# A change to a kernel

A Trainium2 kernel in raw Bass. Each change is traced through the code before it is run; then its result is given, and at the end why.

## The inputs

From the reference program:

~~~python
D_MODEL = 1024
BATCH = 1
SEQ = 256
DEPTH = 2
MIX_W = D_MODEL // 4
N_BRANCH = 4
CHUNK = 64
EPS = 1e-6
ROPE_BASE = 10000.0
CONV_K = 4
RET_HEADS = 4
RET_DK = MIX_W // RET_HEADS
RET_DV = MIX_W // RET_HEADS
SSD_HEADS = 4
SSD_P = MIX_W // SSD_HEADS
SSD_N = 128
SSD_GROUPS = 2
SSD_CONV_CH = MIX_W + 2 * SSD_GROUPS * SSD_N
GLA_HEADS = 4
GLA_DK = MIX_W // (2 * GLA_HEADS)
GLA_DV = MIX_W // GLA_HEADS
GLA_RANK = 16
GLA_TAU = 16.0
ML_HEADS = 4
ML_DK = MIX_W // ML_HEADS
ML_DV = MIX_W // ML_HEADS
D_FF = 2816
N_EXPERTS = 8
TOP_K = 2
EXPERT_FF = 2816
IN_SIZES = (
    MIX_W, MIX_W, MIX_W, MIX_W,
    MIX_W, SSD_CONV_CH, SSD_HEADS,
    GLA_HEADS * GLA_DK, GLA_HEADS * GLA_DK, MIX_W, MIX_W, GLA_RANK,
    2 * MIX_W, MIX_W, MIX_W, ML_HEADS, ML_HEADS,
    N_BRANCH * D_MODEL,
)
IN_COLS = sum(IN_SIZES)
MIX_WIDTH = D_MODEL
ATTN_WIDTH = MIX_WIDTH // 2
POOL_WIDTH = MIX_WIDTH - ATTN_WIDTH
HEAD_DIM = 64
N_HEADS = ATTN_WIDTH // HEAD_DIM
N_KV_HEADS = 2
def setup_inputs(seed=0):
    out = dict(first_inputs(seed))
    for name, value in second_inputs(seed + 1).items():
        if name != "x":
            out[name + "_2"] = value
    return out
def setup_inputs(seed=0):
    import zlib
    import numpy as np
    out = dict(_drawn_inputs(seed))
    spreads = {}
    factors = {'ret_norm_g': 7.205,
     'ssd_conv_b': 3.326,
     'ssd_norm_g': 4.197,
     'gla_b_alpha': 3.688,
     'gla_norm_g': 4.197,
     'ml_conv_b': 4.495,
     'ml_b_i': 64.0,
     'ml_norm_g': 8.0,
     'ffn_norm_g': 2.792,
     'b_in_2': 4.612,
     'g_pre_mix_2': 3.868,
     'g_post_mix_2': 4.072,
     'g_pre_ffn_2': 3.47,
     'g_post_ffn_2': 4.366}
    for name, (base, spread) in spreads.items():
        noise = np.random.default_rng([zlib.crc32(name.encode()), seed]).standard_normal(out[name].shape)
        drawn = base * np.exp(spread * noise) if base else spread * noise
        out[name] = jnp.asarray(drawn.astype(out[name].dtype))
    for name, factor in factors.items():
        out[name] = (out[name] * factor).astype(out[name].dtype)
    return out
~~~

## The kernel

This version passes the check below. Parts that the changes do not touch are left out, as marked.

~~~python
from contextlib import ExitStack
import numpy as np
import concourse.bass as bass
from concourse import mybir
F32 = mybir.dt.float32
I32 = mybir.dt.int32
U8 = mybir.dt.uint8
F32R = mybir.dt.float32r
ALU = mybir.AluOpType
ACT = mybir.ActivationFunctionType
AXX = mybir.AxisListType.X
P = 128
T = 256
NT = T // P
# ... lines 15 to 17 left out
MIX = D // 4
NB = 4
NH = 4
HD = MIX // NH
# ... lines 22 to 26 left out
BANK = 512
# ... lines 28 to 35 left out
QH, KVH = 8, 2
# ... lines 37 to 39 left out
COLS = {}
# ... lines 41 to 46 left out
PIECE = 2048
# ... lines 48 to 55 left out
class Board:
# ... lines 57 to 60 left out
    def sem(self, name):
# ... lines 62 to 68 left out
class Engine:
# ... lines 70 to 74 left out
    def wait_ge(self, *names):
        for name in names:
            if name is None or self.board.joined(name):
                continue
            key = self.board.found(name)
            if self.split_piece is not None and not self.splitting:
                self.reach = max(self.reach, self.board.need.get(key, 0))
                self.split()
            if self.idle and key not in self.board.at:
                continue
            self.past(*self.board.at[key])
# ... lines 86 to 95 left out
    def past(self, sem, value):
        if self.passed.get(sem, 0) < value:
            self.passed[sem] = value
            self.unit.wait_ge(self.board.sem(sem), value)
    def own(self):
        if self.last is not None:
            self.past(*self.last)
    def then_inc(self, instruction, *names, sem=None, by=1):
        part = "" if sem else self.board.part
        sem = sem or part + self.done
        self.counts[sem] = self.counts.get(sem, 0) + by
        instruction.then_inc(self.board.sem(sem), by)
        for name in names:
            value = sem, self.counts[sem]
            assert self.board.at.setdefault((part, name), value) == value, (part, name)
            self.board.need[part, name] = max(self.reach, self.board.need.get((part, name), 0))
        if by == 1:
            self.last = (sem, self.counts[sem])
        return instruction
    def bank(self, name):
        return self.board.bank_of[self.board.part, name]
# ... lines 117 to 121 left out
class Tensor(Engine):
# ... lines 123 to 126 left out
    def take(self, name, ring="all"):
        rings = {"all": range(7), "modulation": range(7, 8), "low": range(4), "high": range(4, 8), "pair": range(2), "middle": range(2, 6),
                 "top": range(6, 8), "spare": range(4, 7)}
        i = self.turn.get(ring, 0)
        self.turn[ring] = i + 1
        b = rings[ring][i % len(rings[ring])]
        if b in self.held:
            self.wait_ge(("free", self.held[b]))
        self.held[b] = name
        self.board.bank_of[self.board.part, name] = self.banks[b]
        return self.banks[b]
    def look_ahead(self):
        pieces, first = self.board.in_ring, (self.unread or [self.taken])[0]
        here, oldest = bisect_left(pieces, self.taken), bisect_left(pieces, first)
        behind = pieces[here:min(here + self.ahead, oldest + NSPLIT)]
        self.reach = max([self.reach] + [p + 1 for p in behind if p < first + NRAW])
    def then_inc(self, instruction, *names, **how):
        for name in names:
            if name[0] == "read" and name[1] in self.unread:
                self.unread.remove(name[1])
                self.look_ahead()
        return super().then_inc(instruction, *names, **how)
# ... lines 149 to 153 left out
def program(nc, a, out):
    with ExitStack() as ctx:
        def sb(stage, name, n, dt=F32):
            return stage.enter_context(nc.sbuf_tensor(name, [P, n], dt))[:, :]
        tok3 = lambda ap: ap.rearrange("p (t n) -> p t n", t=NT)
        heads = lambda ap: ap.rearrange("p (t h n) -> p t h n", t=NT, h=NH)
        tiles = lambda ap: ap.rearrange("p (c t) -> p c t", t=T)
        rep = lambda ap, n: ap.unsqueeze(1).broadcast_to([P, n, ap.shape[-1]])
# ... lines 162 to 177 left out
        bank8 = ctx.enter_context(nc.psum_tensor("bank", [P, 8 * BANK], F32))
# ... lines 179 to 187 left out
        def const(name):
            o, n = CONST[name]
            return cst[:, o:o + n]
        def col(name, l, i=0, n=1, rows=P):
            o = COLUMN[(name, l)] + i
            return cols[0:rows, o:o + n]
# ... lines 194 to 244 left out
        fg = sb(stage, "final_gain", D)
        inner = ExitStack()
        hf32 = sb(inner, "router_tokens", KD * T)
        idx = inner.enter_context(nc.sbuf_tensor("idx", [P, NT * NE], mybir.dt.uint32))
# ... lines 249 to 252 left out
        pick, put = sb(way, "pick", NT * NE * P, F32R), sb(way, "put", NE * T, F32R)
        pick4 = pick.rearrange("p (t e n) -> p t e n", t=NT, e=NE)
        put3 = put.rearrange("p (e t) -> p e t", e=NE)
        gathered = [tuple(sb(way, f"slots_{z}{i}", KD * 2 * P, F32R).rearrange("p (k n) -> p k n", k=KD)
                          for z in ("hi", "lo")) for i in range(2)]
        out_hi, out_lo = sb(way, "outputs_hi", D, F32R), sb(way, "outputs_lo", D, F32R)
        ff_mem["sparse"] = ff_memory(way, "moe_sparse", 1)
        way.close()
        inner.close()
        xhi, xlo = tok3(hThi), tok3(hTlo)
        router3 = tiles(hf32)
        mod = sb(stage, "mod", MOD)
        m3 = mod.rearrange("p (s d) -> p s d", s=6)
        attention = ExitStack()
        tables_in = sb(attention, "attention_tables", a["poolm"].shape[1])
        poolm, rot2 = tables_in[:, 0:4 * SC], tables_in[:, 4 * SC:4 * SC + P]
# ... lines 269 to 278 stand in the diff
        attended = [both_attended[:, half_of(i)] for i in range(2)]
        by_head = lambda ap: ap.rearrange("p (h n) -> p h n", h=QH)
# ... lines 281 to 287 stand in the diff
        inner.close()
        inner = ExitStack()
        beside = sb(inner, "hi_beside", PIECE, F32R), sb(inner, "lo_beside", PIECE, F32R)
        inner.close()
        attention.close()
        stage.close()
        def chunk_rows(w, k0, nk, c0, n):
            return w[k0 * P:(k0 + nk) * P, c0:c0 + n].rearrange("(k p) n -> p k n", p=P)
        def half_piece(w, k0, c0):
            return PIECE, [(lambda ap: ap.rearrange("p (k n) -> p k n", k=4), chunk_rows(w, k0, 4, c0, BANK))]
# ... lines 298 to 321 left out
        full = lambda parts, n=2 * P: [z[:, 0:KD * n].rearrange("p (k n) -> p k n", k=KD) for z in parts]
# ... lines 323 to 354 left out
        def tensor_program(t):
            mm, transpose = t.unit.matmul, t.unit.transpose
            def group(dst, pairs, start=True, stop=True):
                for i, (l_, r_) in enumerate(pairs):
                    m = mm(dst, l_, r_, start=start and i == 0, stop=stop and i == len(pairs) - 1)
                    if i < len(pairs) - 1:
                        continue
                return m
            def product(dst, quads, start=True, stop=True):
                return group(dst, [z for (lh, ll), (rh, rl) in quads for z in ((lh, rh), (lh, rl), (ll, rh))], start, stop)
# ... lines 365 to 381 left out
            def transposes(bank, blocks):
                for j, block in enumerate(blocks):
                    m = transpose(bank[:, j * P:(j + 1) * P], block, ident)
                return m
# ... lines 386 to 393 left out
            def stat_tokens(k, tt):
                return hi3[:, k, pick_tokens(tt)], lo3[:, k, pick_tokens(tt)]
            def project_tokens(name, w, c0, stage, halves=range(2), ring="all"):
                for half in halves:
                    read, parts = piece(name, half_piece(w, 4 * half, c0))
                    for tt in range(NT):
                        token_product(name, parts, stage, half, tt, ring, *([read] if tt == NT - 1 else []))
            def project_by_tokens(name, w, c0, stage, ahead=lambda tt, half: None):
                both = []
                for tt in range(NT):
                    for half in range(2):
# ... lines 405 to 407 left out
                        read, parts = both[half]
# ... lines 409 to 416 left out
            def project_features(w, c, stage, bank, at):
                for tt in range(NT):
                    t.wait_ge(("hT", stage, tt))
                return product(bank[:, at:at + T], [((w[0][:, k, c:c + P], w[1][:, k, c:c + P]), (hi3[:, k, :], lo3[:, k, :]))
                                                    for k in range(KD)])
            def two_features(name, w, c0, stage, lo_on="V"):
                read, parts = piece(name, full_piece(w, c0), lo_on)
# ... lines 424 to 426 left out
                t.then_inc(m, ("full", name), read)
            def modulation_piece(l, c, k):
                bank = t.take(("mod", l, c), "modulation") if k == 0 else t.bank(("mod", l, c))
                t.wait_ge("c_ready")
                read, w = piece(("d", l, c, k), wide_piece(a["ada_w"][l], k, c * PIECE), None)
# ... lines 432 to 434 left out
                t.then_inc(m, read, *([("full", ("mod", l, c))] if k == KD - 1 else []))
# ... lines 436 to 449 left out
            def normed_features(l, b, ring="all"):
                t.wait_ge(("normed", l, b))
                bank = t.take(("yT", l, b), ring)
                t.then_inc(transposes(bank, [tok3(obuf)[:, tt, c * P:(c + 1) * P] for c in range(2) for tt in range(NT)]),
# ... lines 454 to 471 left out
            def mixer_step(l, step):
                w, here = a["w_in"][l], (l, "mix")
                kind, _, n = step.partition(".")
                if step == "z":
                    read, parts = piece(("z", l), strips_piece(w, [(COLS[z], 32) for z in ("sdt", "ga", "mi", "mf")]))
                    bank = t.take(("z", l))
                    t.then_inc(project_features(full(parts, P), 0, here, bank, 0), ("full", ("z", l)), read)
                elif step == "alpha":
# ... lines 480 to 483 left out
                    t.then_inc(group(bank[:, 0:T], [(cols[0:16, at:at + P], gate_feat[0:16, :])]), ("full", ("alpha", l)))
# ... lines 485 to 497 left out
                elif step == "p1.3":
                    read, parts = piece(("p1z", l), full_piece(w, COLS["sz"]))
                    wf = full(parts)
                    for tt in range(NT):
                        bank = t.take(("p1z", l, tt))
                        m = product(bank[:, 0:MIX], [(stat_tokens(k, tt), (wf[0][:, k, :], wf[1][:, k, :])) for k in range(KD)])
                        t.then_inc(m, ("full", ("p1z", l, tt)), *([read] if tt else []))
# ... lines 505 to 522 left out
                elif kind[0] == "g" and kind[1] != "l":
# ... lines 524 to 528 left out
                    read, parts = held[name]
# ... lines 530 to 543 left out
            def merge(l, b, tokens):
# ... lines 545 to 547 left out
                read, parts = held[name]
                w, yp = pairs_of(parts), [tiles(z) for z in y_parts[b % 2]]
                t.wait_ge(("y", l, b))
                for tt in tokens:
                    for hf in range(2):
# ... lines 553 to 557 left out
                        t.then_inc(m, ("full", ("a", l, b, tt, hf)), *([read, ("y_read", l, b)] if tt and hf else []))
            def retention(l, n):
                if n == 1:
                    for i in range(2):
# ... lines 562 to 564 left out
                        t.then_inc(group(bank[:, :], [(const("rot"), rot_raw[:, 2 * i * T:2 * (i + 1) * T])]),
# ... lines 566 to 619 left out
            def feed_forward(tag, key, nt, nets, tokens, ready, ring_up, ring_y, between, first_features=None, last_features=None):
# ... lines 621 to 657 left out
                for i in range(len(todo) + 2):
# ... lines 659 to 666 left out
                    elif i < len(todo):
                        for half in range(2):
                            read, parts = up_weights(i, half)
# ... lines 670 to 673 left out
                    if i >= 2:
# ... lines 675 to 678 left out
                        if nt == 1 or i < len(todo):
                            read, parts = down_weights(i - 2)
# ... lines 681 to 698 left out
            def experts_router(l):
# ... lines 700 to 713 left out
                t.then_inc(group(bank[0:1, 2 * NE:3 * NE], [(const("ones")[:, 0:1], taken8[:, 0:NE]),
# ... lines 715 to 722 left out
            def sparse_experts(l):
# ... lines 724 to 736 left out
                def scatter(e, tt):
                    t.wait_ge(("put_ready", e // 2))
                    for hf in range(2):
                        t.wait_ge(("outputs", e, hf))
                        bank = t.take(("back", e, tt, hf), "middle" if e == NE - 1 else "top")
                        m = group(bank[:, :], [(put3[:, e, pick_tokens(tt)], z[:, half_of(hf)]) for z in (out_hi, out_lo)])
# ... lines 743 to 753 left out
                    gather(0, k)
                t.ahead = AHEAD
                feed_forward("sparse", ("moe",), 1, nets_of(l), tokens, lambda e, tt, k: ("slots_ready", e // 2, k), "middle", "pair", between)
                for step in behind_chunks:
                    run(step)
            def second_mixer(l, here):
                w = a["w_in2"][l]
                def rotate(i):
# ... lines 762 to 773 stand in the diff
                        bank = t.take(("q2", l, i, j))
# ... lines 775 to 797 stand in the diff
                rotate(0)
                next(second)
                def head_scores(tt, h4):
                    nk = (tt + 1) * P
                    t.wait_ge(("qrot", l, h4), ("qrot", l, 2))
                    for odd in range(2):
                        bank = t.take(("att", l, tt, h4, odd))
                        rows = slice(odd * HD, (odd + 1) * HD)
                        for j in range(2):
                            m = mm(bank[:, j * T:j * T + nk], qrot3[rows, 2 * h4 + j, pick_tokens(tt)],
                                   qrot3[rows, 4 + (h4 ^ odd), 0:nk], start=True, stop=True)
                        t.then_inc(m, ("full", ("att", l, tt, h4, odd)))
                def pooled_sums(pair):
                    bank = t.take(("pool", l, pair))
                    t.wait_ge(("u", l))
                    for g_ in (2 * pair, 2 * pair + 1):
                        gs, at = slice(g_ * P, (g_ + 1) * P), (g_ % 2) * T
                        group(bank[:, at:at + P], [(ut3[:, 0, gs], pm3[:, g_, 0:P])])
                        m = group(bank[:, at + P:at + T], [(ut3[:, 0, gs], pm3[:, g_, P:T]), (ut3[:, 1, gs], pm3[:, g_, T:SC])])
                    t.then_inc(m, ("full", ("pool", l, pair)))
                def pooled_mix(pair):
                    bank = t.take(("poolw", l, pair))
                    t.wait_ge(("pooled", l, pair))
                    for g_ in (2 * pair, 2 * pair + 1):
# ... lines 822 to 877 left out
                read, parts = out_piece(0, 1)
# ... lines 879 to 886 left out
                for tt in range(NT):
                    for i, (hf, half) in enumerate(rest):
                        if tt == 0:
                            three.append(out_piece(hf, half))
                        read, parts = three[i]
# ... lines 892 to 942 left out
        def split_high(s, p):
# ... lines 944 to 952 left out
            s.then_inc(s.unit.activation(split_slots(p)[0][:, 0:n], slot_of_ring(raw, p, NRAW)[:, 0:n], ACT.Copy),
                       ("hi", p), sem="weights_hi")
        def split_low(e, p, sem):
# ... lines 956 to 958 left out
            e.then_inc(e.unit.tensor_tensor(lo[:, 0:n], slot_of_ring(raw, p, NRAW)[:, 0:n], hi[:, 0:n].bitcast(F32), ALU.subtract),
                       ("lo", p), sem=sem)
# ... lines 961 to 966 left out
        def two_ways(e, sparse, dense):
            start = e.state()
            def way(part, steps):
# ... lines 970 to 978 left out
                e.unit.sem_inc(board.sem(e.done + "_way_end"), 1)
# ... lines 980 to 1003 left out
        def scalar_program(s):
            act, load = s.unit.activation, s.unit.dma_start
# ... lines 1006 to 1022 left out
            def modulation_row(l, c):
# ... lines 1024 to 1028 left out
                s.then_inc(load(mod_raw[l:l + 1, c * PIECE:(c + 1) * PIECE], mod_row), ("row_out", l, c), sem="modulation_row_out", by=16)
                row_of_chunk[0] = "row_out", l, c
            def collect_modulation(l):
# ... lines 1032 to 1034 left out
                for i, src in enumerate((mod_raw[l], a["ada_b"][l], a["mod_gain"][l])):
                    s.then_inc(load(v3[:, i, :], rows48(src)), *([("mod_rows", l)] if i == 2 else []), sem="modulation_rows_in", by=16)
            def store_modulation(l):
                s.wait_ge(("mod_made", l))
                s.then_inc(load(mod_ready[l].rearrange("(r n) -> r n", n=P), mrow[0:MOD // P, 0:P]), ("mod_out", l),
                           sem="modulation_out", by=16)
            def load_shift_and_scale(l, half):
                c0 = 3 * half * D
                s.then_inc(load(mod[:, c0:c0 + 2 * D], mod_ready[l:l + 1, c0:c0 + 2 * D].broadcast_to([P, 2 * D])), ("mod_in", l, half),
                           sem=f"shift_in_{half}", by=16)
            def load_gate(l, half):
                c0 = (3 * half + 2) * D
                s.then_inc(load(mod[:, c0:c0 + D], mod_ready[l:l + 1, c0:c0 + D].broadcast_to([P, D])), ("gate_in", l, half),
                           sem=f"gate_in_{half}", by=16)
# ... lines 1049 to 1055 stand in the diff
                s.then_inc(load(rows_t, a["rows1"][l:l + 1, :].broadcast_to([P, 4 * MIX + NH])), ("row_parameters", l),
                           sem="row_parameters_in", by=16)
            def side(name, bank, dst, c0, tt):
                s.then_inc(act(tok3(dst)[:, tt], bank[:, c0:c0 + MIX], ACT.Tanh, scale=0.5), ("side_tanh", name, tt))
            def conv_in(l, name, bank_name, pad3, conv3, i):
                s.wait_ge(("full", bank_name), (name + "_padded", l))
                s.then_inc(act(pad3[:, 2 * i:2 * i + 2, PAD:], tiles(s.bank(bank_name)[:, :]), ACT.Copy), ("free", bank_name))
                s.own()
                for c in (2 * i, 2 * i + 1):
                    s.then_inc(act(conv3[:, c, :], pad3[:, c, 0:T], ACT.Identity, scale=col(name + "_w", l, c),
                                   bias=col(name + "_b", l, c)), (name + "_first", l, c))
# ... lines 1067 to 1080 left out
            def head_outputs(l, name):
                for tt in range(NT):
                    s.wait_ge(("full", ((name, l), tt)))
                    s.then_inc(act(tok3(obuf)[:, tt], s.bank(((name, l), tt))[:, 0:MIX], ACT.Copy), ("free", ((name, l), tt)),
# ... lines 1085 to 1088 left out
            def mixer_step(l, step):
# ... lines 1090 to 1097 left out
                elif step == "rows1":
                    s.then_inc(act(aneg[0:NH, :], col("a_log", l, rows=NH), ACT.Exp), ("aneg", l))
# ... lines 1100 to 1103 left out
                elif step in ("p0.0", "p0.1"):
                    i = int(n)
                    s.wait_ge(("full", ("p0", l, i)))
                    s.then_inc(act(tiles(rot_raw)[:, 2 * i:2 * i + 2, :], tiles(s.bank(("p0", l, i))[:, :]), ACT.Copy),
                               ("rot_raw", l, i), ("free", ("p0", l, i)))
                elif step == "p0.2":
                    for tt in range(NT):
                        s.wait_ge(("full", (("p0v", l), tt)))
                        bank = s.bank((("p0v", l), tt))
                        s.then_inc(act(tok3(rv)[:, tt], bank[:, 0:MIX], ACT.Copy), *([("rv", l)] if tt else []))
# ... lines 1114 to 1123 left out
                elif step == "p2.2":
                    for tt in range(NT):
                        s.wait_ge(("full", (("p2v", l), tt)))
                        bank = s.bank((("p2v", l), tt))
                        s.then_inc(act(mva4[:, tt, :, 0:HD], bank[:, 0:MIX].rearrange("p (h n) -> p h n", h=NH), ACT.Copy),
                                   *([("mva", l)] if tt else []))
                        s.then_inc(act(tok3(mo)[:, tt], bank[:, MIX:2 * MIX], ACT.Tanh, scale=0.5), ("free", (("p2v", l), tt)),
# ... lines 1131 to 1136 left out
                elif step == "p3.1":
                    for tt in range(NT):
                        s.wait_ge(("full", (("p3v", l), tt)))
                        bank = s.bank((("p3v", l), tt))
                        s.then_inc(act(tok3(gv)[:, tt], bank[:, 0:MIX], ACT.Copy), *([("gv", l)] if tt else []))
# ... lines 1142 to 1146 left out
                elif kind[0] == "g" and kind[1] != "l" and n[1] == "b":
                    b, hf = int(kind[1]), int(n[0])
                    s.wait_ge(("merged", l, b - 2) if b >= 2 else None)
                    for tt in range(NT):
                        name = ("g", l, b, hf), tt
                        s.wait_ge(("full", name))
                        s.then_inc(act(tok3(gate_t[b % 2])[:, tt, half_of(hf)], s.bank(name)[:, :], ACT.Tanh, scale=0.5),
# ... lines 1154 to 1202 left out
            def sparse_experts(l):
# ... lines 1204 to 1209 left out
                def run(step):
                    if step is not None and step[0] == "put":
                        pair = step[1]
                        s.wait_ge(("full", ("put", pair)))
                        s.then_inc(act(put3[:, 2 * pair:2 * pair + 2, :], tiles(s.bank(("put", pair))[:, :]), ACT.Copy),
# ... lines 1215 to 1262 left out
            def second_mixer(l):
# ... lines 1264 to 1272 left out
                for g_ in range(4):
                    s.wait_ge(("full", ("poolw", l, g_ // 2)))
                    s.then_inc(act(hi3[:, 4 + g_, :], s.bank(("poolw", l, g_ // 2))[:, (g_ % 2) * T:(g_ % 2 + 1) * T], ACT.Copy,
# ... lines 1276 to 1287 left out
            s.then_inc(load(cols[:, at:at + KD], a["cols"][:, at:at + KD]), "c_in", sem="c_in", by=16)
            s.then_inc(load(cst[:, 0:FIRST], a["const"][:, 0:FIRST]), "first_tables", sem="first_tables_in", by=16)
            s.then_inc(load(cols[:, 0:at], a["cols"][:, 0:at]), "columns", sem="columns_in", by=16)
            s.wait_ge("c_in")
            s.then_inc(act(cc, col("c", 0, 0, KD), ACT.Silu), "c_ready")
            for l in range(DEPTH):
# ... lines 1294 to 1314 left out
                if l % 2 == 0:
                    collect_modulation(l)
                    def between(i):
                        if i == 0:
                            s.then_inc(load(angles[:, 3 * T:4 * T].bitcast(I32), a["positions"].broadcast_to([P, T])), "positions",
                                       sem="positions_in", by=16)
# ... lines 1321 to 1370 left out
        def vector_program(v):
            tensor, scalar, stt = v.unit.tensor_tensor, v.unit.tensor_scalar, v.unit.scalar_tensor_tensor
            vcopy, scan, reduce = v.unit.tensor_copy, v.unit.tensor_tensor_scan, v.unit.tensor_reduce
# ... lines 1374 to 1429 left out
            def head_norm(l, b, side_, lone=False):
# ... lines 1431 to 1439 left out
                g_ = src.rearrange("p (g n) -> p g n", n=w_)
# ... lines 1441 to 1445 left out
            def merge(l, b, tokens):
                g3 = tok3(gate_t[b % 2])
                v.wait_ge(("gate", l, b))
                for tt in tokens:
                    for hf in range(2):
# ... lines 1451 to 1453 left out
                        here, sum_ = g3[:, tt, half_of(hf)], merged3[:, tt, half_of(hf)]
# ... lines 1455 to 1471 left out
            def mixer_step(l, step):
# ... lines 1473 to 1628 left out
                elif step == "glaE":
# ... lines 1630 to 1634 left out
                    for i in range(8):
                        half = ((P,) + GLA_LEVELS)[i]
                        two = lambda ap: ap.rearrange("p (n c) -> p n c", c=2 * half)
                        v.then_inc(tensor(two(glaX[i]), two(glaG), two(glaG)[:, :, half - 1:half].broadcast_to([P, T // (2 * half), 2 * half]),
# ... lines 1639 to 1648 left out
            def gla(l, n):
                if n == 10:
                    v.then_inc(tensor(tok3(gr), tok3(gr), grow(2), ALU.mult))
# ... lines 1652 to 1662 left out
                    v.then_inc(tensor(xo, xo, v.bank(names(tt, hf))[:, :], ALU.add), ("free", names(tt, hf)),
                               *([("x_added", l, where, tt)] if hf else []))
# ... lines 1665 to 1695 left out
            def pick_slots(pair):
                for tt in range(NT):
                    e = tt * NE + 2 * pair
                    v.then_inc(tensor(pick4[:, tt, 2 * pair:2 * pair + 2, :], rep(const("slots"), 2),
                                      slot_of[:, e:e + 2].unsqueeze(2).broadcast_to([P, 2, P]), ALU.is_equal), *([("picked", pair)] if tt else []))
            def experts_router(l):
                v.wait_ge(("full", "logits"))
                v.then_inc(vcopy(lg, v.bank("logits")[:, 0:NT * NE]), ("free", "logits"))
# ... lines 1704 to 1712 left out
                v.then_inc(vcopy(idf, idx[:, :]))
# ... lines 1714 to 1716 left out
                for tt in range(NT):
                    v.then_inc(scalar(first8[:, e8(tt)], const("iota8"), idf[:, tt * NE:tt * NE + 1], None, ALU.is_equal))
                    v.then_inc(scalar(lg[:, e8(tt)], const("iota8"), idf[:, tt * NE + 1:tt * NE + 2], None, ALU.is_equal))
# ... lines 1720 to 1726 left out
                v.then_inc(tensor(slot_of, taken8, places[:, 0:NT * NE], ALU.mult), ("free", "places"))
                v.own()
                v.then_inc(vcopy(flag[0:1, :], most[0:1, :]), "slots_known")
# ... lines 1730 to 1745 left out
            def sparse_experts(l):
                def run(step):
# ... lines 1748 to 1754 left out
                    elif step[0] == "gather":
# ... lines 1756 to 1758 left out
                        for j in range(2):
                            v.then_inc(stt(lo[:, k + j, :], v.bank(("slots", pair, k))[:, j * T:(j + 1) * T], col("ffn_g", l, k + j),
# ... lines 1761 to 1808 left out
                def add(tt):
                    v.wait_ge(("root", where, tt))
                    v.own()
                    v.then_inc(stt(x3[:, tt], xn3[:, tt], stat[:, 4 + tt:5 + tt], x3[:, tt], ALU.mult, ALU.add), ("x_added", where, tt))
# ... lines 1813 to 1864 left out
            def second_mixer(l):
                def rotate(i):
                    two = slice(2 * i, 2 * i + 2)
                    v.wait_ge(("full", ("rot2", l, i)))
                    v.then_inc(tensor(qrot3[:, two, :], tiles(v.bank(("rot2", l, i))[:, :]), rep(sn_, 2), ALU.mult), ("free", ("rot2", l, i)))
                    v.then_inc(tensor(qraw3[:, two, :], qraw3[:, two, :], rep(cs_, 2), ALU.mult))
                    v.own()
                    v.then_inc(tensor(qrot3[:, two, :], qrot3[:, two, :], qraw3[:, two, :], ALU.add), ("qrot", l, i))
                def queries(i, j):
                    v.wait_ge(("full", ("q2", l, i, j)))
                    v.then_inc(scalar(qraw3[:, 2 * i + j, :], v.bank(("q2", l, i, j))[:, 0:T], col("b_q", l, 2 * i + j), None, ALU.add),
                               ("free", ("q2", l, i, j)), *([("qraw", l, i)] if j else []))
                eight = lambda z, tt: z[:, tt * QH:(tt + 1) * QH]
                def masked(tt, h4):
                    nk = (tt + 1) * P
                    for odd in range(2):
# ... lines 1881 to 1883 left out
                        v.then_inc(stt(prob[tt][:, 4 * h4 + odd:4 * h4 + odd + 3:2, 0:nk], b3, HD ** -0.5,
                                       rep(banded[:, 0:nk] if tt else causal, 2), ALU.mult, ALU.add), ("free", name))
                def greatest(tt):
                    v.own()
                    v.then_inc(reduce(eight(max8, tt), prob[tt][:, :, 0:(tt + 1) * P], AXX, ALU.max))
                    v.own()
                    v.then_inc(tensor(eight(max8, tt), eight(max8, tt), sink8, ALU.max))
                    v.own()
                    v.then_inc(scalar(eight(neg8, tt), eight(max8, tt), -1.0, None, ALU.mult), ("neg_max", l, tt))
                    v.then_inc(tensor(eight(max8, tt), sink8, eight(max8, tt), ALU.subtract), ("sink_low", l, tt))
# ... lines 1894 to 1909 stand in the diff
                queries(1, 0)
                rotate(2)
                rotate(0)
                queries(1, 1)
                v.wait_ge(("attention_tables", 0))
                v.own()
                masked(0, 0)
                masked(1, 0)
# ... lines 1918 to 1924 left out
                for pair in range(2):
                    v.wait_ge(("full", ("pool", l, pair)))
                    v.then_inc(vcopy(pooled[:, 2 * pair * T:2 * (pair + 1) * T], v.bank(("pool", l, pair))[:, :]), ("pooled", l, pair),
                               ("free", ("pool", l, pair)))
                for h2 in range(QH // 2):
# ... lines 1930 to 1932 left out
                    v.then_inc(vcopy(probT_[0][:, 2 * h2:2 * h2 + 2, 0:P], b3), ("free", name),
# ... lines 1934 to 1940 left out
                for g_ in range(4):
                    v.wait_ge(("poolw_hi", l, g_ // 2))
                    v.then_inc(stt(lo3[:, 4 + g_, :], v.bank(("poolw", l, g_ // 2))[:, (g_ % 2) * T:(g_ % 2 + 1) * T], col("pool_scale", l, g_),
# ... lines 1944 to 1956 left out
            def rope_step(i):
# ... lines 1958 to 1964 left out
                if i == 1:
                    v.wait_ge("positions")
                    v.then_inc(vcopy(ang, angles[:, 3 * T:4 * T].bitcast(I32)))
                    v.own()
                    v.then_inc(scalar(ang, ang, const("invf"), None, ALU.mult))
# ... lines 1970 to 1988 left out
                elif i == 7:
                    v.wait_ge(("rope", 2), ("rope", 5))
                    v.then_inc(scalar(sn_, sn_, const("rotrow"), None, ALU.mult))
                    v.then_inc(scalar(cs_, cs_, const("rotrow"), const("restrow"), ALU.mult, ALU.add))
# ... lines 1993 to 2033 left out
        def gpsimd_program(g):
            tensor, scalar = g.unit.tensor_tensor, g.unit.tensor_scalar
            def inverse_root(dst, sums, n, ready, name):
# ... lines 2037 to 2039 left out
                g.then_inc(tensor(dst, dst, const("power").broadcast_to(list(dst.shape)), ALU.pow), name)
# ... lines 2041 to 2043 left out
            def collect_modulation(l):
# ... lines 2045 to 2048 left out
                g.then_inc(tensor(v3[:, 0, :], v3[:, 0, :], const("scale_rows")[0:MOD // P, :].broadcast_to([MOD // P, P]), ALU.add))
# ... lines 2050 to 2061 left out
            def joined():
                for tt in range(NT):
# ... lines 2064 to 2070 left out
                    g.then_inc(tensor(both, both, const("power"), ALU.pow), ("root", "modulated", 0, 0, tt))
# ... lines 2072 to 2093 left out
        def sync_program(d):
            for tt in range(NT):
                d.then_inc(d.unit.dma_start(x3[:, tt], a["x"][0, pick_tokens(tt), :]), ("x_in", tt), sem=f"x{tt}_in", by=16)
            for p, (_, _, _, loads) in enumerate(plan):
                before = p - NRAW
                d.wait_ge(None if before < 0 else ("read", before) if plan[before][1] is None else ("lo", before))
                for view, src in loads:
                    d.then_inc(d.unit.dma_start(view(slot_of_ring(raw, p, NRAW)), src), sem=landed(p)[0], by=16)
                if p == 2:
                    d.then_inc(d.unit.dma_start(cst[:, FIRST:], a["const"][:, FIRST:]), sem="tables_in", by=16)
                    d.then_inc(d.unit.dma_start(lmask, a["lmask"]), "tables", sem="tables_in", by=16)
            for tt in range(NT):
                d.wait_ge(("x_added", ("ffn2", DEPTH - 1), tt))
                d.then_inc(d.unit.dma_start(out[0, pick_tokens(tt), :], x3[:, tt, :]), *(["stored"] if tt else []), sem="result_out", by=16)
# ... lines 2108 to 2140 left out
def constant_tables():
    parts, at = [], 0
    p = np.arange(P)
    def add(name, table):
        nonlocal at
        table = np.broadcast_to(np.asarray(table, np.float32), (P, np.shape(table)[-1]))
        CONST[name] = (at, table.shape[1])
        at += table.shape[1]
        parts.append(table)
    add("ident", np.eye(P))
    add("power", np.full((P, 1), -0.5))
    half = HD // 2
    rot = np.zeros((P, P))
    for m in range(P):
        if m % HD < half:
# ... lines 2156 to 2163 left out
    i = np.concatenate([np.arange(T), np.arange(P, T)])
    j = np.concatenate([np.zeros(T), np.full(P, P)])[None, :] + p[:, None]
    lag = i[None, :] - j
    tri = lag >= 0
    log_gamma = np.log1p(-np.exp2(-5.0 - np.arange(NH)))
    add("decay", np.concatenate([np.where(tri, np.exp(np.maximum(lag, 0) * g), 0) * HD ** -0.5 for g in log_gamma], 1))
    add("tri", tri)
    add("ones", np.ones((P, T)))
    add("iota8", np.arange(NE)[None, :])
    add("scale_rows", np.isin(p // (D // P), (1, 4)).astype(np.float32)[:, None])
    add("slots", np.arange(1, P + 1)[None, :])
    swap = np.zeros((P, P))
    swap[(p + HD) % P, p] = 1.0
    add("swap", swap)
    hr = ROT // 2
    rot2 = np.zeros((P, P))
    for m in range(P):
        r = m % HD
        if r < hr:
            rot2[m + hr, m] = -1.0
        elif r < ROT:
            rot2[m - hr, m] = 1.0
    inv2 = (np.float32(500000.0) ** (-np.arange(0, ROT, 2, dtype=np.float32) / np.float32(ROT))).astype(np.float32)
    add("invf", np.where(p % HD < ROT, inv2[(p % HD) % hr], 0.0)[:, None])
    add("rotrow", (p % HD < ROT).astype(np.float32)[:, None])
    add("restrow", (p % HD >= ROT).astype(np.float32)[:, None])
# ... lines 2190 to 2202 left out
def column_parameters(v):
    parts, at = [], 0
    def add(name, l, table):
        nonlocal at
        if table.shape[0] < P:
            table = np.concatenate([table, np.zeros((P - table.shape[0], table.shape[1]), table.dtype)], 0)
        COLUMN[(name, l)] = at
        at += table.shape[1]
        parts.append(table)
    chunks = lambda r: r.reshape(-1, P).T
    for l in range(DEPTH):
        add("mix_g", l, chunks(v["mix_norm_g"][l]))
        add("ffn_g", l, chunks(v["ffn_norm_g"][l]))
        add("ssd_conv_w", l, chunks(v["ssd_conv_w"][l].reshape(-1)))
        add("ssd_conv_b", l, chunks(v["ssd_conv_b"][l]))
        add("ml_conv_w", l, chunks(v["ml_conv_w"][l].reshape(-1)))
        add("ml_conv_b", l, chunks(v["ml_conv_b"][l]))
        add("b_alpha", l, chunks(v["gla_b_alpha"][l]))
        add("w_alpha", l, v["gla_w_alpha"][l])
        for name, key in (("dt_bias", "ssd_dt_bias"), ("a_log", "ssd_a_log"), ("b_i", "ml_b_i"), ("b_f", "ml_b_f")):
            add(name, l, v[key][l].reshape(NH, 1))
        add("b_q", l, chunks(v["b_in_2"][l, 0:512]))
        k = chunks(v["b_in_2"][l, 512:640])
        add("b_k", l, k)
        add("pool_scale", l, chunks(v["pool_scale_2"][l]))
    add("router", 0, v["router_w"][0].reshape(KD, P, NE).transpose(1, 0, 2).reshape(P, KD * NE))
    add("c", 0, chunks(v["c_2"][0]))
    return np.concatenate(parts, 1)
def arrange(v):
    const, lmask, poolm = constant_tables()
    rows1 = np.concatenate([v["ret_norm_g"], v["ssd_norm_g"], v["gla_norm_g"], v["ml_norm_g"], v["ssd_d"]], 1)
    same = np.ones((DEPTH, D), np.float32)
    mod_gain = np.concatenate([same, v["g_pre_mix_2"], v["g_post_mix_2"], same, v["g_pre_ffn_2"], v["g_post_ffn_2"]], 1)
    arrays = {
        "const": const, "lmask": lmask, "poolm": poolm, "cols": column_parameters(v), "rows1": rows1,
        "mod_gain": mod_gain, "final_g": v["final_norm_g"][None, :], "x": v["x"], "positions": v["positions_2"], "ada_w": v["ada_w_2"],
        "ada_b": v["ada_b_2"], "w_in2": v["w_in_2"], "b_in2": v["b_in_2"], "sinks": v["sinks_2"],
# ... lines 2240 to 2257 left out
~~~

## The check

Each version is built for the chip and then run in the instruction-level simulator with its race detector on. The run must end, and the outputs must be finite and agree with the reference within bounds. A version can fail by a data race, a semaphore race, a deadlock, NaN or inf, wrong values, a read of memory that it has not written, or a refusal by the build. The simulator fills memory that was never written with NaN and refuses most reads of bytes that still belong to an earlier tile. The race detector takes semaphore waits and drains, with what follows from them, as order. Queue order serves between TensorE's matmuls and transposes, except in the row-tile case below; on another engine it does not order a compute instruction's write after an earlier compute instruction's read, whatever the distance. It also counts as data races, when nothing orders them, two engines on one PSUM bank and 32-partition quadrant, reads included; two matmuls from different row tiles of one tiling mode into one bank and quadrant; and two Pool instructions in which different Q7 cores both read or both write the same 16 partitions, the cores being counted from each operand's start partition. A wait on an engine's compute instruction covers its earlier compute instructions. Most reads of SBUF or PSUM bytes last written under another tensor's name are refused, padding included.

## Change 1, to the kernel above

~~~diff
--- before.py
+++ after.py
@@ -269,10 +269,10 @@
         causal, banded = tables_in[:, 4 * SC + P:4 * SC + 2 * P], tables_in[:, 4 * SC + 2 * P:]
         pm3 = poolm.rearrange("p (g n) -> p g n", g=4)
         pw = sb(attention, "pool_weights", 4 * P).rearrange("p (g n) -> p g n", g=4)
-        brow = sb(attention, "bias_rows", P + BANK)
+        brow = sb(attention, "bias_rows", 2 * P + BANK)
         inner = ExitStack()
         qraw, qrot = sb(inner, "qraw", 6 * T), sb(inner, "qrot", 6 * T)
-        vtok, utok = sb(inner, "vtok", NT * P), sb(inner, "utok", NT * BANK)
+        kvtok, utok = sb(inner, "keys_values", NT * 2 * P), sb(inner, "utok", NT * BANK)
         probT = sb(inner, "probT", QH * T)
         pooled = sb(inner, "pooled", 4 * T)
         both_attended = sb(inner, "attended", 2 * BANK)
@@ -281,7 +281,8 @@
         prob = [by_head(fg), by_head(xn)]
         probT_ = [by_head(qraw[:, 0:QH * P]), by_head(probT)]
         squared, scaled = (pooled, both_attended), tok3(probT)
-        qraw3, qrot3, vt3, ut3 = tiles(qraw), tiles(qrot), tok3(vtok), tok3(utok)
+        qraw3, qrot3, kv3, ut3 = tiles(qraw), tiles(qrot), tok3(kvtok), tok3(utok)
+        vt3, swapped3 = kv3[:, :, P:2 * P], tok3(utok[:, 0:NT * P])
         inner.close()
         inner = ExitStack()
         ff_mem["ffn2"] = ff_memory(inner, "ffn2", NT)
@@ -762,12 +763,17 @@
                     bank = t.take(("rot2", l, i))
                     t.wait_ge(("qraw", l, i), ("attention_tables", 0))
                     t.then_inc(group(bank[:, :], [(rot2, qraw[:, 2 * i * T:2 * (i + 1) * T])]), ("full", ("rot2", l, i)))
-                def values(tt):
+                def keys_values(tt):
                     for half in range(2):
                         t.wait_ge(("hT", here, tt, 4 * half))
-                        m = product(v_bank[:, tt * P:(tt + 1) * P], [(stat_tokens(k, tt), (wf[0][:, k, P:2 * P], wf[1][:, k, P:2 * P]))
-                                                                     for k in range(4 * half, 4 * half + 4)], half == 0, half == 1)
+                        m = product(kv_bank[:, tt * 2 * P:(tt + 1) * 2 * P],
+                                    [(stat_tokens(k, tt), (wf[0][:, k, :], wf[1][:, k, :])) for k in range(4 * half, 4 * half + 4)],
+                                    half == 0, half == 1)
                     return m
+                def turn_keys():
+                    bank = t.take(("kT", l))
+                    t.wait_ge(("keys_by_tokens", l))
+                    t.then_inc(transposes(bank, [z[:, tt, 0:P] for z in (kv3, swapped3) for tt in range(NT)]), ("full", ("kT", l)))
                 def queries(i):
                     read, parts = piece(("q2", l, i), full_piece(w, i * 2 * P))
                     for j in range(2):
@@ -775,23 +781,19 @@
                         m = project_features(full(parts), j * P, here, bank, 0)
                         t.then_inc(m, ("full", ("q2", l, i, j)), *([read] if j else []))
                         yield
-                v_bank = t.take(("v2", l))
+                kv_bank = t.take(("kv2", l))
                 features(xn3, here, lambda tt, k: ("modulated", l, 0, tt), (0,))
                 t.ahead = 0
                 read, parts = piece(("kv2", l), full_piece(w, 512))
                 wf = full(parts)
-                values(0)
+                t.then_inc(keys_values(0), ("full", ("kv2", l, 0)))
                 features(xn3, here, lambda tt, k: ("modulated", l, 0, tt), (1,))
                 t.ahead = AHEAD
                 t.look_ahead()
-                t.then_inc(values(1), ("full", ("v2", l)))
-                bank = t.take(("k2", l))
-                t.then_inc(project_features(wf, 0, here, bank, 0), ("full", ("k2", l)), read)
+                t.then_inc(keys_values(1), ("full", ("kv2", l, 1)), read)
                 first, second = queries(0), queries(1)
                 next(first)
-                bank = t.take(("swap", l))
-                t.wait_ge(("kraw", l))
-                t.then_inc(group(bank[:, 0:T], [(const("swap"), qraw3[:, 4, :])]), ("full", ("swap", l)))
+                turn_keys()
                 next(first)
                 next(second)
                 rotate(2)
@@ -1049,7 +1051,7 @@
             def load_attention(l):
                 if l == 0:
                     s.then_inc(load(tables_in, a["poolm"]), ("attention_tables", 0), sem="attention_tables_in", by=16)
-                s.then_inc(load(brow, a["b_in2"][l:l + 1, 640:1280].broadcast_to([P, P + BANK])), sem="attention_rows_in", by=16)
+                s.then_inc(load(brow, a["b_in2"][l:l + 1, 512:1280].broadcast_to([P, 2 * P + BANK])), sem="attention_rows_in", by=16)
                 s.then_inc(load(sink8, a["sinks"][l:l + 1, :].broadcast_to([P, QH])), sem="attention_rows_in", by=16)
                 s.then_inc(load(pw, a["pool_w"][l].rearrange("g p n -> p g n")), ("attention_rows", l), sem="attention_rows_in", by=16)
             def load_row_parameters(l):
@@ -1894,16 +1896,21 @@
                 def tokens_of_pool(tt):
                     name = ("u2", l), tt
                     v.wait_ge(("full", name))
-                    v.then_inc(tensor(ut3[:, tt, :], v.bank(name)[:, :], brow[:, P:P + BANK], ALU.add), ("free", name),
+                    v.then_inc(tensor(ut3[:, tt, :], v.bank(name)[:, :], brow[:, 2 * P:], ALU.add), ("free", name),
                                *([("u", l)] if tt else []))
-                v.wait_ge(("attention_rows", l), ("full", ("v2", l)))
-                v.then_inc(tensor(vt3, v.bank(("v2", l))[:, 0:T].rearrange("p (t n) -> p t n", t=NT), rep(brow[:, 0:P], NT), ALU.add),
-                           ("v", l), ("free", ("v2", l)))
-                v.wait_ge(("full", ("k2", l)))
-                v.then_inc(scalar(qraw3[:, 4, :], v.bank(("k2", l))[:, 0:T], col("b_k", l), None, ALU.add), ("kraw", l), ("free", ("k2", l)))
+                v.wait_ge(("attention_rows", l))
+                bank = v.bank(("kv2", l))
+                for tt in range(NT):
+                    v.wait_ge(("full", ("kv2", l, tt)))
+                    v.then_inc(tensor(kv3[:, tt, :], bank[:, tt * 2 * P:(tt + 1) * 2 * P], brow[:, 0:2 * P], ALU.add),
+                               *([("v", l), ("free", ("kv2", l))] if tt else []))
+                    v.own()
+                    for g_ in range(KVH):
+                        v.then_inc(vcopy(swapped3[:, tt, g_ * HD:(g_ + 1) * HD], kv3[:, tt, (1 - g_) * HD:(2 - g_) * HD]),
+                                   *([("keys_by_tokens", l)] if tt and g_ else []))
                 queries(0, 0)
-                v.wait_ge(("full", ("swap", l)))
-                v.then_inc(vcopy(qraw3[:, 5, :], v.bank(("swap", l))[:, 0:T]), ("qraw", l, 2), ("free", ("swap", l)))
+                v.wait_ge(("full", ("kT", l)))
+                v.then_inc(vcopy(qraw3[:, 4:6, :], tiles(v.bank(("kT", l))[:, :])), ("qraw", l, 2), ("free", ("kT", l)))
                 queries(0, 1)
                 if l == 0:
                     normed(1)
~~~

### Trace

1. The hunks, in order.
- `brow` grows from `P + BANK` (640) to `2 * P + BANK` (768) columns.
- `vtok` (256 columns) becomes `kvtok`, named "keys_values" (512 columns).
- `kv3` is `kvtok` as [P, 2, 256]; `vt3` is its columns 128:256; `swapped3` is `utok[:, 0:256]` as [P, 2, 128].
- TensorE: `values` becomes `keys_values`, 256 columns per token tile into `kv_bank`; a new `turn_keys` transposes four blocks into bank `("kT", l)`.
- TensorE order: `kv_bank = t.take(("kv2", l))`; events `("full", ("kv2", l, 0))` and `("full", ("kv2", l, 1))`; the `k2` projection and the `swap` matmul go; `read` moves to `keys_values(1)`.
- ScalarE: the `brow` load starts at column 512 of `b_in2` instead of 640.
- VectorE: the pool bias moves to `brow[:, 2 * P:]`; a loop over `tt` evacuates `kv_bank` into `kv3`, copies halves into `swapped3` and signals `("keys_by_tokens", l)`; one copy fills `qraw3[:, 4:6, :]` from `kT`.

2. Shapes and bias columns. The load takes `512:1280`, 768 columns, equal to the new `brow`. Columns 0:128 of `brow` are `b_in2` 512:640, the slice that `column_parameters` uses for `b_k`; 128:256 are 640:768, the old value bias; 256:768 are 768:1280, the old `brow[:, P:P + BANK]`. The weight piece is `full_piece(w, 512)`, viewed 256 wide: keys in 0:128, values in 128:256, matching `brow[:, 0:2 * P]`. The growth in SBUF is 128 + 256 fp32 columns, 1536 bytes per partition; the total cannot be formed because allocation lines are left out.

3. Where the matmuls land. `t.take` returns one bank of `BANK = 512` fp32 columns. `keys_values(0)` writes columns 0:256 and `keys_values(1)` columns 256:512, each on 128 partitions. Both token tiles therefore sit in one bank and in all four of its quadrants. Each output is 256 columns, under the 512 limit.

4. Accumulation flags. For `tt = 0`, half 0 covers k = 0..3 with `start=True` on the first of 12 matmuls, half 1 covers k = 4..7 with `stop` on the last. That group is complete before `tt = 1` starts. The Trainium skill, page "PSUM — Partial Sum Buffer", states that a first matmul clears the written-bits of the bank and leaves the data. The start of `tt = 1` so leaves the finished sums in 0:256 readable. The values are right on this count.

5. What ordered the old read? Old VectorE waited on `("full", ("v2", l))`, attached to `values(1)`, and read columns 0:256 of the bank in one instruction. Every TensorE write to that bank was finished by then. That wait is removed.

6. The new read, trip `tt = 0`. VectorE runs `v.wait_ge(("full", ("kv2", l, 0)))` and then reads `bank[:, 0:256]`. This event is attached to the last matmul of `keys_values(0)`. It orders the read after the writes of 0:256 and says nothing about the 24 matmuls of `keys_values(1)`, which write `kv_bank[:, 256:512]` later in the TensorE stream.

7. Does TensorE wait for that read before writing 256:512? Between the two calls stand `features(xn3, here, ..., (1,))`, `t.ahead = AHEAD` and `t.look_ahead()`; `look_ahead` only sets `reach`. Inside `keys_values(1)` the waits are `("hT", here, 1, 0)` and `("hT", here, 1, 4)`. The `tt = 0` read carries no event name: `("v", l)` and `("free", ("kv2", l))` are attached only `if tt`. A wait on a later VectorE instruction would cover it, so the question is whether the `hT` producers for tile 1 follow this read on VectorE.

8. Position of the `hT` producers. The bodies of `features` and of the `hT` signals are left out. The printed VectorE `second_mixer` has only definitions before `v.wait_ge(("attention_rows", l))` and then the new loop. After the `tt = 0` read come `v.own()`, two `vcopy` into `swapped3`, and at once `v.wait_ge(("full", ("kv2", l, 1)))`. No printed instruction in that gap signals `hT` or any name that TensorE waits on. If the `hT` events of tile 1 come from VectorE, they are issued before the loop, since after it they would sit behind a wait on their own consumer; in the passing order the first instruction here already waited on `values(1)`, which needs them. So they precede the read and do not cover it. The `split()` hook inside `Engine.wait_ge` can insert weight-splitting work at a wait, and its body is left out; `keys_values(1)` reuses `wf` and calls no `piece`, so no printed line makes it wait on such work.

9. The pair. VectorE reads bank `("kv2", l)` columns 0:256 after `keys_values(0)`; TensorE writes the same bank, columns 256:512, partitions 0 to 127, with no semaphore in either direction. The Trainium skill, page "PSUM — Partial Sum Buffer", states that two engines on one bank and quadrant collide even at different addresses, and that guards belong on the bank, not the address. The check counts this as a data race. The missing order is a property of the wait graph, present at `l = 0` on every schedule.

10. Trip `tt = 1`. The read of 256:512 waits on `("full", ("kv2", l, 1))`, after all writes, and frees the bank. `v.own()` orders each pair of `vcopy` after the write of `kv3[:, tt, :]`. With `HD = 64`, g = 0 copies 64:128 into 0:64 and g = 1 copies 0:64 into 64:128, the exchange that the `swap` table made. One PSUM input per VectorE instruction holds.

11. `turn_keys`. It waits on `("keys_by_tokens", l)`, the last of four copies, which covers the earlier VectorE writes. Blocks go j = 0, 1 from `kv3` and j = 2, 3 from `swapped3`, columns 0:512 of a fresh bank. `tiles` splits it as [2, 256]: row 4 of `qraw3` gets keys for tokens 0..255, row 5 the swapped keys. VectorE reads it after `("full", ("kT", l))`. No cycle appears: `keys_by_tokens` needs only the two `kv2` events, issued before `turn_keys`.

12. Reuse of `utok`. `swapped3` is written under the tensor's own name before TensorE reads it. `tokens_of_pool` later overwrites it; its call site is left out, but it waits on `("full", ("u2", l), tt)`, and VectorE's wait on `("full", ("kT", l))` comes early in this function. Earlier users of these bytes, and of the shifted `inner` tensors, are in lines left out.

13. The moved `read` sits on the last matmul that reads `wf`, now in `keys_values(1)`. The number of `take` calls falls from three (`v2`, `k2`, `swap`) to two; every taken name still receives a `free`.

14. Weighing. Indices, biases, flags and the new transposes trace clean. One fault follows from printed lines: the early VectorE read of `kv_bank[:, 0:256]` is unordered against the TensorE writes to 256:512 of the same bank. It is met in layer 0 of the second mixer, before any effect of the `utok` reuse. Space is a lesser unknown. The forecast is a data race by PSUM bank conflict.

Verdict before the run: it fails with a data race (chance of passing: 7 in 100).

### Result

The version failed with a data race.

~~~text
PsumBankConflict: PSUM bank conflict (core 0): DVE READ(bank) and the earlier PE WRITE(bank) both use PSUM bank 2, partitions 0-31, and nothing orders them: the earlier instruction is PE instruction #7463 and engine DVE is only synchronized with PE instructions through #7439.
Prior Instruction I-15632 :  PE Matmult out=[dt.float32@bank_set+1280:[[4096, 128], [1, 256]]] in=[dt.float32r@whi_set+5888:[[6144, 128], [1, 256]], dt.float32r@hTlo_set+1920:[[2048, 128], [1, 128]]] start_tensor_calc=False stop_tensor_calc=True tile_size=(128, 128) tile_position=(0, 0)  update:S[tensor_done]++1
Current Instruction I-25867 : DVE TensorTensor wait:S[tensor_done]>=414 out=[dt.float32@keys_values_set:[[512, 128], [1, 256]]] in=[dt.float32@bank_set+1024:[[4096, 128], [1, 256]], dt.float32@bias_rows_set:[[768, 128], [1, 256]]] op=AluOpType.add  update:S[vector_done]++1
~~~

## Trying a fix

Step 9 found it. In bank 2, DVE reads from `bank_set+1024` after `tensor_done>=414`, synchronized through PE #7439; PE #7463 writes from +1280. The gap of 24 is `keys_values(1)`, ending at k = 7. The first read must wait for that last matmul, as the old one did.

~~~diff
--- before.py
+++ after.py
@@ -1902,5 +1902,5 @@
                 bank = v.bank(("kv2", l))
                 for tt in range(NT):
-                    v.wait_ge(("full", ("kv2", l, tt)))
+                    v.wait_ge(("full", ("kv2", l, 1)))
                     v.then_inc(tensor(kv3[:, tt, :], bank[:, tt * 2 * P:(tt + 1) * 2 * P], brow[:, 0:2 * P], ALU.add),
                                *([("v", l), ("free", ("kv2", l))] if tt else []))
~~~

Both reads of the bank now follow `keys_values(1)`, and nothing in that product waits on the loop, so no cycle appears. The passing version placed its first VectorE evacuation behind the same point, which also protects the bytes under `kvtok`. No bank, byte or instruction is added. The remaining risk is a second fault that the first one hid, chiefly the earlier writing of `utok` over bytes whose former users stand in left-out lines. Chance of passing: 86 in 100.

The patched version passed the check.

The run confirms that waiting for `keys_values(1)` before the first read removes the race and leaves no deadlock; the patched version was not run on a chip. The patch cures the fault. It gives up the evacuation of tile 0 beside tile 1's matmuls, and nothing printed now waits on `("full", ("kv2", l, 0))`. That the bytes under `kvtok` are also protected, and that no cycle arises through the `hT` waits, rested on left-out lines.

## Why change 1 failed

The rule is from the Trainium skill's page "PSUM — Partial Sum Buffer": two engines on one bank and 32-partition quadrant must be ordered, even at disjoint columns. The earlier kernel also put both tiles in `v_bank`, but its one read waited on `("full", ("v2", l))`, attached to `values(1)`.

A chip would be harmed when the two accesses overlap in time: that page gives `PSUM_COLLISION`, status 1004, and wrong data for the reader (not run).

The trace in hindsight. Steps 6 and 9 decided it, and both hold. Step 8 rested on left-out lines (`features`, the `hT` signals, `split()`); the message settles that no wait there orders the pair. That the conflict is met in layer 0, as step 14 says, is likely, as the message names no layer. Step 11's "only" is too strong: the loop also stands behind the wait on `("attention_rows", l)`, which the kernel before the change had too. The space doubt of steps 2 and 14 is settled, since the version was built and ran. Step 12's `utok` reuse also rested on left-out lines; the patched version keeps `swapped3` in `utok` and the check accepts it, with the first evacuation placed behind `keys_values(1)` as in the kernel before the change.

To carry over. When one wait on a full PSUM bank is split into per-tile waits so that evacuation starts earlier, check whether TensorE still has matmuls to write into that bank in the 32-partition quadrants that are read. Disjoint columns do not separate two engines; a bank per tile, disjoint quadrants, or an order between the accesses, such as a wait on the last write, does.
